# A change to a kernel

A Trainium2 kernel in Tile. Each change is traced through the code before it is run; then its result is given, and at the end why.

## The inputs

From the reference program:

~~~python
D_MODEL = 1024
BATCH = 1
SEQ = 256
DEPTH = 1
RET_HEADS = 8
RET_QK_DIM = 64
RET_V_DIM = 128
RET_CHUNK = 128
ROPE_BASE = 10000.0
MOBA_HEADS = 8
MOBA_HEAD_DIM = 64
MOBA_BLOCK = 256
MOBA_TOPK = 3
MOBA_Q_CHUNK = 32
REL_BUCKETS = 32
REL_MAX_DIST = 2048
PEER_HEADS = 8
PEER_N_KEYS = 128
PEER_N_EXPERTS = PEER_N_KEYS * PEER_N_KEYS
PEER_QUERY_DIM = 256
PEER_TOPK = 16
PEER_TOKEN_CHUNK = 128
NORM_EPS = 1e-6
NEG_INF = -1e30
RET_QK_W = RET_HEADS * RET_QK_DIM
RET_V_W = RET_HEADS * RET_V_DIM
MOBA_W = MOBA_HEADS * MOBA_HEAD_DIM
IN_SIZES = (RET_QK_W, RET_QK_W, RET_V_W, RET_V_W, MOBA_W, MOBA_W, MOBA_W, D_MODEL, D_MODEL)
IN_WIDTH = sum(IN_SIZES)
kernel_name = "hybrid_retention_moba_peer_layer"
_drawn_inputs = setup_inputs
def setup_inputs(seed: int = 0) -> dict:
    key = jax.random.key(seed)
    ks = jax.random.split(key, 14)
    f32 = jnp.float32
    nrm = lambda k, shape, scale: jax.random.normal(k, shape, f32) * scale
    return {
        "x": nrm(ks[0], (BATCH, SEQ, D_MODEL), 1.0),
        "mix_norm_g": 1.0 + nrm(ks[1], (DEPTH, D_MODEL), 0.1),
        "w_in": nrm(ks[2], (DEPTH, D_MODEL, IN_WIDTH), D_MODEL ** -0.5),
        "ret_w_branch": nrm(ks[3], (DEPTH, RET_V_W, D_MODEL), RET_V_W ** -0.5),
        "moba_q_gain": 1.0 + nrm(ks[4], (DEPTH, MOBA_HEAD_DIM), 0.1),
        "moba_k_gain": 1.0 + nrm(ks[5], (DEPTH, MOBA_HEAD_DIM), 0.1),
        "moba_w_branch": nrm(ks[6], (DEPTH, MOBA_W, D_MODEL), MOBA_W ** -0.5),
        "rel_bias": nrm(ks[7], (REL_BUCKETS, MOBA_HEADS), 0.5),
        "w_out": nrm(ks[8], (DEPTH, D_MODEL, D_MODEL), D_MODEL ** -0.5),
        "ffn_norm_g": 1.0 + nrm(ks[9], (DEPTH, D_MODEL), 0.1),
        "peer_w_q": nrm(ks[10], (DEPTH, D_MODEL, PEER_HEADS * PEER_QUERY_DIM), D_MODEL ** -0.5),
        "peer_sub_keys": nrm(ks[11], (DEPTH, PEER_HEADS, 2, PEER_N_KEYS, PEER_QUERY_DIM // 2), (PEER_QUERY_DIM // 2) ** -0.5),
        "peer_u": nrm(ks[12], (DEPTH, PEER_N_EXPERTS, D_MODEL), D_MODEL ** -0.5),
        "peer_v": nrm(ks[13], (DEPTH, PEER_N_EXPERTS, D_MODEL), D_MODEL ** -0.5),
    }
def setup_inputs(seed=0):
    import zlib
    import numpy as np
    out = dict(_drawn_inputs(seed))
    spreads = {}
    factors = {'moba_q_gain': 6.11,
     'moba_k_gain': 5.314,
     'ffn_norm_g': 8.0,
     'peer_w_q': 3.923,
     'peer_sub_keys': 3.931,
     'peer_u': 4.33,
     'peer_v': 3.913}
    for name, (base, spread) in spreads.items():
        noise = np.random.default_rng([zlib.crc32(name.encode()), seed]).standard_normal(out[name].shape)
        drawn = base * np.exp(spread * noise) if base else spread * noise
        out[name] = __import__('jax').numpy.asarray(drawn.astype(out[name].dtype))
    for name, factor in factors.items():
        out[name] = (out[name] * factor).astype(out[name].dtype)
    return out
~~~

## The kernel

This version passes the check below. Parts that the changes do not touch are left out, as marked.

~~~python
import math
from contextlib import ExitStack
from functools import partial
import numpy as np
import concourse.bass as bass
import concourse.tile as tile
from concourse import mybir
from concourse._compat import with_exitstack
F32 = mybir.dt.float32
F32R = mybir.dt.float32r
BF16 = mybir.dt.bfloat16
F16 = mybir.dt.float16
I16 = mybir.dt.int16
I32 = mybir.dt.int32
U32 = mybir.dt.uint32
AF = mybir.ActivationFunctionType
OP = mybir.AluOpType
AX = mybir.AxisListType
P = 128
S = 256
NT = S // P
D = 1024
KC = D // P
H = 8
NK = 128
NE = NK * NK
NG = 64
NXP = 16
NXG = 4
NXV = 1
NX = NXP * NXG
NA = S - NG - NX
ND = S - NG - NXP * NXV
RING = 6
GATHER_V = 0.65
GATHER = 1.04
GATHER_G = 1.14
RAWS = 6
AHEAD = 4
TAHEAD = 2
BUDGET_Q = 1.7
BUDGET = 1.5
GSTEP = 1.92
LAG_G = 2
SCRATCH = 88
TOPK = 16
HELD = [0, 1, 2, 8, 14, 21] + list(range(26, 62, 6)) + [61, 66]
HELD0 = 2
FOLD = 48
NPRE = 18
STEP = 7
PRE0 = 14
PERIOD = 3
TURN = ()
WARM = 8
GROW = 96
SK = 16
NP = H * TOPK
NJ = NP // 2
NU = NJ + NX
NV = NJ + NXP * NXV
PLAIN = [6 + 10 * i for i in range(6)]
EPS = 1e-6
NEG = -1e30
LOWEST = -3.4e38
CAND = [(0, 1, TOPK), (1, 1, 8), (2, 2, 5), (4, 4, 3), (8, 8, 1)]
COFF = np.concatenate([[0], np.cumsum([a * b for _, a, b in CAND])]).tolist()
NCAND = COFF[-1]
@with_exitstack
def layer_kernel(ctx, tc, x, mix_norm_g, w_in, ret_w_branch, moba_q_gain, moba_k_gain, moba_w_branch,
                 rel_bias, w_out, ffn_norm_g, peer_w_q, peer_sub_keys, peer_u, peer_v,
                 c_rope, c_decay, c_col, c_bucket, out, dbg=None):
    nc = tc.nc
    V, A, G, T = nc.vector, nc.scalar, nc.gpsimd, nc.tensor
    ctx.enter_context(tc.manual_schedule())
    cp = ctx.enter_context(tc.tile_pool(name="cp", bufs=1))
    rg = ctx.enter_context(tc.tile_pool(name="rg", bufs=1))
    hp_ = ctx.enter_context(tc.tile_pool(name="hp", bufs=1))
    psum = ctx.enter_context(tc.tile_pool(name="ps", bufs=1, space=bass.MemoryType.PSUM))
    dr = ctx.enter_context(tc.tile_pool(name="dr", bufs=1, space=bass.MemoryType.DRAM))
    def dump(name, t):
        if dbg is not None and name in dbg:
            nc.sync.dma_start(dbg[name], t)
    def acc(i):
        return psum.tile([P, 512], F32, name="acc", tag=f"acc{i}", bufs=2)
    def side():
        return psum.tile([P, 512], F32, name="side", bufs=4)
    raw_ring = rg.tile([P, RAWS, 1024], F32, name="raw_ring")
    raw_count = [0]
    def raw_tile(n=1):
        i = raw_count[0] % RAWS
        raw_count[0] += n
        assert i + n <= RAWS
        return raw_ring[:, i] if n == 1 else raw_ring[:, i:i + n]
    def hi_tile(dt=F32R):
        return rg.tile([P, 1024], dt, name="rhi_", tag="rhi", bufs=4)
    def lo_tile(dt=F32R):
        return rg.tile([P, 1024], dt, name="rlo_", tag="rlo", bufs=4)
    x_flat = x.rearrange("b s d -> (b s) d")
    out_flat = out.rearrange("b s d -> (b s) d")
    def row(src):
        return bass.AP(tensor=src.tensor, offset=src.offset, ap=[[0, P], [1, D]])
    tasks = []
    def add(gen, front=False):
        tasks.insert(0, gen) if front else tasks.append(gen)
    def advance(g):
        try:
            next(g)
            return True
        except StopIteration:
            tasks.remove(g)
            return False
    def pump(n=3):
        for g in list(tasks)[:n]:
            if g in tasks:
                advance(g)
    def finish(g):
        while g in tasks:
            advance(g)
    def split_to(hi, lo, src, engine=V):
        A.activation(hi, src, AF.Copy)
        engine.tensor_tensor(lo, src, hi.bitcast(F32), op=OP.subtract)
    def rsqrt_(pool, a, shape, name):
        y = pool.tile(shape, F32, name=name + "y", bufs=2)
        m = minus_half if len(shape) == 2 else minus_half.rearrange("p (a b) -> p a b", a=shape[1])
        G.tensor_tensor(y, a, m[:, :shape[1]], op=OP.pow)
        return y
    xt = cp.tile([P, NT, D], F32, name="xt", tag="b8")
    nc.sync.dma_start(xt[:, 0, :512], x_flat[:P, :512])
    nc.scalar.dma_start(xt[:, 0, 512:], x_flat[:P, 512:])
    h2 = cp.tile([P, D], F32, name="h2", tag="h2")
    r2 = cp.tile([P, NT], F32, name="r2")
    x1d = dr.tile([P, NT, D], F32, name="x1d")
    h2x = dr.tile([NX, D], F32, name="h2x")
    h2y = dr.tile([NXG, H, NXP, D], F32, name="h2y")
    eix = dr.tile([NXG, H, NXP, TOPK], I32, name="eix")
    gx = [dr.tile([NXG, H, NXP, TOPK], F32, name=f"gx{i}") for i in range(2)]
    hTf = cp.tile([P, KC, NA], F32, name="hTf", tag="hTf")
    hh = [hp_.tile([P, 4, S], F32R, name="hh", bufs=2) for _ in range(2)]
    hl = [hp_.tile([P, 4, S], F32R, name="hl", bufs=2) for _ in range(2)]
    turned = dr.tile([NPRE, P, D], F32, name="turned")
    ident = cp.tile([P, P], F32, name="ident")
    iota = cp.tile([P, P], F32, name="iota")
    minus_half = cp.tile([P, NT * H], F32, name="minus_half")
    c1 = ExitStack()
    ap = c1.enter_context(tc.tile_pool(name="ap", bufs=1, side="right"))
    wk = c1.enter_context(tc.tile_pool(name="wk", bufs=1, side="right"))
    def t4(shape, name, dt=F32):
        return wk.tile(shape, dt, name=name, tag="t4", bufs=3)
    def t2(shape, name):
        return wk.tile(shape, F32, name=name, tag="t2", bufs=4)
    pieces = []
    def unit(src, kc, n0, lhs, mode, epilogue, before=None):
        u = {"lhs": lhs, "kc": kc, "mode": mode, "epi": epilogue, "before": before, "o": None}
        for k0 in range(0, kc, 2):
            pieces.append((u, src, k0, n0))
    raws, splits = {}, {}
    def load(i):
        if i < len(pieces):
            u, src, k0, n0 = pieces[i]
            raws[i] = raw_tile()
            nc.sync.dma_start(raws[i].rearrange("p (k n) -> p k n", k=2),
                              src[k0 * P:(k0 + 2) * P, n0:n0 + 512].rearrange("(k p) n -> p k n", p=P))
    def cut(i, engine=V):
        if i < len(pieces):
            hi, lo = hi_tile(), lo_tile()
            split_to(hi, lo, raws.pop(i), engine)
            splits[i] = (hi, lo)
    def products(i):
        u, src, k0, n0 = pieces[i]
        hi, lo = splits.pop(i)
        kc = u["kc"]
        if k0 == 0:
            if u["before"]:
                u["before"]()
            u["o"] = [acc(i) for i in range(2)]
        o = u["o"]
        lh, ll = u["lhs"]
        def parts(j):
            k, n = k0 + j, slice(j * 512, (j + 1) * 512)
            return k, lh[k // 4][:, k % 4, :], ll[k // 4][:, k % 4, :], hi[:, n], lo[:, n]
        if u["mode"] == "nat":
            for t in range(NT):
                s = slice(t * P, (t + 1) * P)
                for j in range(2):
                    k, xh, xl, wh, wl = parts(j)
                    T.matmul(o[t], xh[:, s], wh, start=(k == 0), stop=False)
                    T.matmul(o[t], xh[:, s], wl, start=False, stop=False)
                    T.matmul(o[t], xl[:, s], wh, start=False, stop=(k == kc - 1))
        else:
            for j in range(2):
                k, xh, xl, wh, wl = parts(j)
                for b in range(4):
                    s = slice(b * P, (b + 1) * P)
                    d = o[b // 2][:, (b % 2) * S:(b % 2 + 1) * S]
                    T.matmul(d, wh[:, s], xh, start=(k == 0 and b % 2 == 0), stop=False, skip_group_check=True)
                    T.matmul(d, wh[:, s], xl, start=False, stop=False, skip_group_check=True)
                    T.matmul(d, wl[:, s], xh, start=False, stop=(k == kc - 1), skip_group_check=True)
        if k0 + 2 == kc:
            g = u["epi"](o)
            add(g, front=True)
            advance(g)
    jp = wk.tile([P, P], I32, name="jp")
    warm = wk.tile([P, 1], F32, name="warm")
    gain1 = ap.tile([P, D], F32, name="gain1", tag="b4a")
    ones = wk.tile([P, P], F32, name="ones")
    nc.scalar.dma_start(gain1[GROW:GROW + 1], mix_norm_g)
    nc.sync.dma_start(xt[:, 1, :], x_flat[P:, :])
    early = ([ap.tile([P, D], F32, name="eraw"), h2],
             [ap.tile([P, D], F32, name="eT"), hTf.rearrange("p k t -> p (k t)")[:, :D]])
    rb = ap.tile([33, H], F32, name="rb")
    rbl = ap.tile([32, H], F32, name="rbl")
    bk = t2([33, 384], "bk")
    bias = ap.tile([P, H, S], F32, name="bias", tag="b8d")
    skew = dr.tile([SK, H, 384], F32, name="skew")
    rope = ap.tile([P, NT, 2, 64], F32, name="rope")
    col = ap.tile([P, 2, H], F32, name="col")
    gain = ap.tile([P, 2], F32, name="gain")
    decay = ap.tile([P, H, P], F32, name="decay", tag="b4b")
    grow2 = ap.tile([P, D], F32, name="grow2")
    ss1 = wk.tile([P, NT], F32, name="ss1")
    ss2 = ap.tile([P, 2, NT], F32, name="ss2")
    def transposed(src, dst, t, scale=1.0):
        p = side()
        for c in range(4):
            T.transpose(p[:, c * P:(c + 1) * P], src[:, c * P:(c + 1) * P], ident)
        A.activation(dst[:, :, t * P:(t + 1) * P], p.rearrange("p (c q) -> p c q", c=4), AF.Copy, scale=scale)
    mqk = [ap.tile([P, 4, S], F32, name=f"mqk{i}", tag="b4" + "de"[i]) for i in range(2)]
    mv = ap.tile([P, NT, 512], F32, name="mv", tag="b4a")
    rqk = [ap.tile([P, 4, S], F32, name=f"rqk{i}", tag="b4" + "fg"[i]) for i in range(2)]
    rqdT = ap.tile([P, 4, P], F32, name="rqdT")
    kdec = ap.tile([P, 512], F32, name="kdec")
    rv = [ap.tile([P, D], F32, name=f"rv{i}", tag="b4" + "hi"[i]) for i in range(2)]
    kv = ap.tile([P, 4, S], F32, name="kv", tag="b4c")
    ret = ap.tile([P, NT, D], F32, name="ret")
    ah = [ap.tile([P, 4, S], F32R, name="ah")]
    al = [ap.tile([P, 4, S], F32R, name="al")]
    def qk_norm(which):
        def epi(o):
            ss = wk.tile([P, NT, H], F32, name="qkss", bufs=2)
# ... lines 241 to 260 left out
    def rotary(which):
        def epi(o):
# ... lines 263 to 277 left out
            x_ = 1 - which
            dst = kdec if which else t2([P, 512], "rqd")
            G.tensor_tensor(dst.rearrange("p (h d) -> p h d", h=H), rs[x_].rearrange("p (h d) -> p h d", h=H),
                            col[:, x_, :, None].to_broadcast([P, H, 64]), op=OP.mult)
# ... lines 282 to 284 left out
            for t in range(NT):
                transposed(rs[t], rqk[which], t)
                yield
            if not which:
                transposed(dst, rqdT, 0)
                yield
        return epi
    def copy_out(dst, j):
        def epi(o):
            for t in range(NT):
                A.activation(dst[t][:, 512 * j:512 * (j + 1)], o[t], AF.Copy)
            yield
        return epi
    def attention():
        ssum = wk.tile([P, NT, H], F32, name="ssum")
        for t in range(NT):
            w = (t + 1) * P
            pr = wk.tile([P, H, S], F32, name="pr")
# ... lines 303 to 315 left out
            sm = wk.tile([P, H], F32, name="smx")
# ... lines 317 to 321 left out
            rs = wk.tile([P, H], F32, name="rs")
# ... lines 323 to 325 left out
            for kt in range(t + 1):
# ... lines 327 to 334 left out
                for i in range(H):
                    h = 2 * (i % 4) + i // 4
                    T.matmul(po[:, h * 64:(h + 1) * 64], prT[:, i, :], mv[:, kt, h * 64:(h + 1) * 64],
                             start=(kt == 0 and i == 0), stop=(kt == t), skip_group_check=True)
            at = t2([P, 512], "at")
            for c in range(2):
# ... lines 341 to 351 left out
    def mv_epi(o):
        for t in range(NT):
            A.activation(mv[:, t, :], o[t], AF.Copy)
        add(att)
        yield
    def retention():
# ... lines 358 to 365 left out
        for t in range(NT):
# ... lines 367 to 377 left out
            st6 = wk.tile([P, H, 6], F32, name="st6")
            mvv = wk.tile([P, H, 2], F32, name="mvv")
            va = wk.tile([P, H], F32, name="va")
            nm = wk.tile([P, H], F32, name="nm")
            os_ = [side() for _ in range(2)]
            for c in range(2):
                for j in range(4):
                    h = 2 * j + c
                    T.matmul(os_[c][:, j * P:(j + 1) * P], st[:, 4 * c + j, :], rv[t][:, h * P:(h + 1) * P],
                             start=(j == 0), stop=(t == 0), skip_group_check=True)
            for j in range(4 if t else 0):
                for c in range(2):
                    b = slice(c * 64, (c + 1) * 64)
# ... lines 391 to 408 left out
    def rv_epi(o):
        for t in range(NT):
            A.activation(rv[t][:, 512:1024], o[t], AF.Copy)
        add(rtn)
        yield
    def gated():
        for t in range(NT):
            for q in range(2):
                p = side()
                for c in range(4):
                    k = 4 * q + c
                    T.transpose(p[:, c * P:(c + 1) * P], ret[:, t, k * P:(k + 1) * P], ident)
                split_to(rh[q][:, :, t * P:(t + 1) * P], rl[q][:, :, t * P:(t + 1) * P],
                         p.rearrange("p (c q) -> p c q", c=4))
                yield
# ... lines 424 to 440 left out
    def by_token(a):
        return a[:, :4, :].rearrange("p k t -> p (k t)").rearrange("p (t n) -> p t n", t=NT)
    def merge_gate(dst, j):
        def epi(o):
            if j == 0:
                for t in range(NT):
                    A.activation(by_token(dst)[:, t], o[t], AF.Sigmoid)
                return
            for b in range(2):
                k = 4 * j + 2 * b
                A.activation(dst[:, k:k + 2, :], o[b].rearrange("p (a t) -> p a t", a=2), AF.Sigmoid)
            yield
        return epi
    def branch_b(j):
        def epi(o):
            if j == 0:
                for t in range(NT):
                    V.tensor_tensor(by_token(sb)[:, t], by_token(sb)[:, t], o[t], op=OP.mult)
                return
            for b in range(2):
                k = 4 * j + 2 * b
                V.tensor_tensor(sb[:, k:k + 2, :], sb[:, k:k + 2, :], o[b].rearrange("p (a t) -> p a t", a=2),
                                op=OP.mult)
            yield
        return epi
# ... lines 466 to 486 left out
                split_to(mh[j][:, 2 * b:2 * b + 2, :], ml[j][:, 2 * b:2 * b + 2, :], m)
            yield
        return epi
    hTd_parts = []
    def residual(j):
        def epi(o):
            xg = []
            for t in range(NT):
                c = slice(512 * j, 512 * (j + 1))
                V.tensor_tensor(xt[:, t, c], xt[:, t, c], o[t], op=OP.add)
            for t in range(NT):
                c = slice(512 * j, 512 * (j + 1))
                a = t2([P, 512], "xg")
                V.tensor_tensor(a, xt[:, t, c], grow2[:, c], op=OP.mult)
                sq = t2([P, 512], "sq2")
                A.activation(sq, xt[:, t, c], AF.Square, accum_out=ss2[:, j, t:t + 1])
                xg.append(a)
            yield
            yield
            for t in range(NT):
                p = side()
                for c in range(4):
                    T.transpose(p[:, c * P:(c + 1) * P], xg[t][:, c * P:(c + 1) * P], ident)
                split_to(qk_h[j][:, :, t * P:(t + 1) * P], qk_l[j][:, :, t * P:(t + 1) * P],
                         p.rearrange("p (c q) -> p c q", c=4))
            if j == 0:
                return
            nc.gpsimd.dma_start(x1d, xt)
            V.tensor_tensor(ss2[:, 0], ss2[:, 0], ss2[:, 1], op=OP.add)
            V.tensor_scalar(ss2[:, 0], ss2[:, 0], 1.0 / D, EPS, op0=OP.mult, op1=OP.add)
            G.tensor_tensor(r2, ss2[:, 0], minus_half[:, :NT], op=OP.pow)
            yield
            V.scalar_tensor_tensor(h2, xt[:, 0, :], r2[:, 0:1], grow2, op0=OP.mult, op1=OP.mult)
            hn = t4([P, D], "hn2")
            V.scalar_tensor_tensor(hn, xt[:, 1, :], r2[:, 1:2], grow2, op0=OP.mult, op1=OP.mult)
            yield
            hp = t4([P, D], "hp")
            A.activation(hp.rearrange("p (k g i) -> p g k i", k=KC, g=4), hn.rearrange("p (g k i) -> p g k i", k=KC, g=4),
                         AF.Copy)
            for src, t0, n0, n in ((h2, NG, P, NA - P), (hn, 0, 0, P)):
                for q in range(2 if n else 0):
                    k = slice(4 * q, 4 * q + 4)
                    p = side()
                    for c in range(4):
                        T.transpose(p[:, c * P:(c + 1) * P], src.rearrange("p (i k) -> p k i", k=KC)[:, 4 * q + c], ident)
                    pv = p.rearrange("p (c q) -> p c q", c=4)[:, :, t0:t0 + n]
                    A.activation(hTf[:, k, n0:n0 + n], pv, AF.Copy)
                yield
            for q in range(2):
                p = side()
                for c in range(4):
                    T.transpose(p[:, c * P:(c + 1) * P], hp[:, (4 * q + c) * P:(4 * q + c + 1) * P], ident)
                hTd_parts.append(p)
            yield
            nc.gpsimd.dma_start(h2x, h2[P - NX:])
            nc.gpsimd.dma_start(h2[NG:], h2[:NG])
            yield
            for n in range(NXG):
                src = h2x[NXP * ((n - NXV) % NXG):][:NXP]
                nc.gpsimd.dma_start(h2y[n].rearrange("h i d -> i h d"), src[:, None, :].to_broadcast([NXP, H, D]))
                yield
        return epi
    def queries(q):
        def epi(o):
            qT = scratch[:, 4096:5120].rearrange("p (j t) -> p j t", j=4)
            for b in range(2):
                A.activation(qT[:, 2 * b:2 * b + 2, :], o[b].rearrange("p (a t) -> p a t", a=2), AF.Copy)
            yield
            if q == 0:
                yield
                yield
                assert sk_task not in tasks
            if q == 3:
                for c in range(TAHEAD):
                    transpose_u(c)
            for t in range(NT):
                p = side()
                for j in range(4):
                    T.matmul(p[:, j * P:(j + 1) * P], qT[:, j, t * P:(t + 1) * P], skT[:, 4 * q + j, :],
                             start=True, stop=True)
                n0 = 512 * (2 * q + t)
                s_sb = scratch[:, n0:n0 + 512].rearrange("p (j i) -> p j i", j=4)
                A.activation(s_sb, p.rearrange("p (j i) -> p j i", j=4), AF.Copy, scale=r2[:, t:t + 1])
                (chain if t == 0 else topk_rest).append(topk(t, q, s_sb))
            yield
        return epi
    att, rtn, gtd = attention(), retention(), gated()
    w0 = w_in[0]
    hx = (hh, hl)
    unit(w0, KC, 3072, hx, "nat", qk_norm(0))
    unit(w0, KC, 3584, hx, "nat", qk_norm(1))
    unit(w0, KC, 4096, hx, "nat", mv_epi)
    unit(w0, KC, 0, hx, "nat", rotary(0))
    unit(w0, KC, 512, hx, "nat", rotary(1))
    unit(w0, KC, 1024, hx, "nat", copy_out(rv, 0))
    unit(w0, KC, 1536, hx, "nat", rv_epi)
    sa = ap.tile([P, KC, S], F32, name="sa")
    sb = ap.tile([P, KC, S], F32, name="sb", tag="b8d")
    unit(w0, KC, 4608, hx, "nat", merge_gate(sa, 0))
    unit(w0, KC, 5120, hx, "T", merge_gate(sa, 1))
    unit(w0, KC, 5632, hx, "nat", merge_gate(sb, 0), before=lambda: finish(att))
    unit(w0, KC, 2048, hx, "nat", swish(0))
    unit(w0, KC, 2560, hx, "nat", swish(1))
    unit(w0, KC, 6144, hx, "T", merge_gate(sb, 1))
    rh = [ap.tile([P, 4, S], F32R, name=f"rh{i}", tag="b4" + "de"[i]) for i in range(2)]
    rl = [ap.tile([P, 4, S], F32R, name=f"rl{i}", tag="b4" + "fg"[i]) for i in range(2)]
    unit(moba_w_branch[0], 4, 0, (ah, al), "nat", branch_b(0))
    unit(moba_w_branch[0], 4, 512, (ah, al), "T", branch_b(1), before=lambda: finish(gtd))
    mh = [ap.tile([P, 4, S], F32R, name=f"mh{i}", tag="b4" + "hi"[i]) for i in range(2)]
    ml = [ap.tile([P, 4, S], F32R, name=f"ml{i}", tag="b4" + "ca"[i]) for i in range(2)]
    unit(ret_w_branch[0], KC, 0, (rh, rl), "nat", branch_a(0))
    unit(ret_w_branch[0], KC, 512, (rh, rl), "T", branch_a(1))
    unit(w_out[0], KC, 0, (mh, ml), "nat", residual(0))
    unit(w_out[0], KC, 512, (mh, ml), "nat", residual(1))
    n_mixer = len(pieces)
    qk_h = [hp_.tile([P, 4, S], F32R, name="hh", bufs=2) for _ in range(2)]
    qk_l = [hp_.tile([P, 4, S], F32R, name="hl", bufs=2) for _ in range(2)]
    for q in range(4):
        unit(peer_w_q[0], KC, 512 * q, (qk_h, qk_l), "T", queries(q))
    def load_rows(tab, c):
        r = raw_tile()
        nc.sync.dma_start(r, tab[0, c * P:(c + 1) * P, :])
        return r
    u_raw, u_T, v_raw, v_cut, w_cut = {}, {}, {}, {}, {}
    sk_at = n_mixer + 5
    def load_any(i):
        if sk_at <= i < sk_at + 2:
            r = raw_tile().rearrange("p (j i) -> p j i", j=H)
            nc.sync.dma_start(r, peer_sub_keys[0].rearrange("h c n d -> n (h c) d")[:, H * (i - sk_at):H * (i - sk_at + 1), :])
            sk_raw.append(r)
            return
        i -= 2 * (i >= sk_at)
        if i < len(pieces):
            load(i)
        elif i < len(pieces) + NK:
            c = i - len(pieces)
            if c in HELD:
                return
            if early_chunk(c):
                u_raw[c] = raw_tile()
                nc.sync.dma_start(u_raw[c], turned[c // STEP])
            elif c in TURN:
                u_raw[c] = raw_tile()
                load_quarters(nc.sync, u_raw[c], c)
            else:
                u_raw[c] = load_rows(peer_u, c)
        elif i < len(pieces) + 2 * NK:
            v_raw[i - len(pieces) - NK] = load_rows(peer_v, i - len(pieces) - NK)
    state = {"loaded": 3}
    sk_raw = []
    def load_to(i):
        while state["loaded"] < i + AHEAD + 2 * (i + AHEAD > sk_at):
            load_any(state["loaded"])
            state["loaded"] += 1
    def transpose_u(c):
        if c < NK and early_chunk(c):
            u_T[c] = u_raw.pop(c)
        elif c in TURN:
            r = u_raw.pop(c)
            u_T[c] = hi_tile(F32)
            for k in range(0, KC, 4):
                turn(u_T[c], r, slice(k, k + 4))
        elif c < NK:
            r = u_raw.pop(c)
            u_T[c] = hi_tile(F32)
            for q in range(2):
                p = side()
                for k in range(4):
                    T.transpose(p[:, k * P:(k + 1) * P], r.rearrange("p (i k) -> p k i", k=KC)[:, 4 * q + k], ident)
                A.activation(u_T[c][:, 512 * q:512 * (q + 1)], p, AF.Copy)
    def early_chunk(c):
        return c % STEP == STEP - 1 and c // STEP < NPRE
    def load_quarters(queue, dst, c):
        src = peer_u[0, c * P:(c + 1) * P, :].rearrange("(b a) (g d) -> g a b d", a=32, g=4)
        for g in range(4):
            queue.dma_start(dst[32 * g:32 * g + 32].rearrange("a (b d) -> a b d", b=4), src[g])
    def turn(dst, src, k):
        V.transpose(dst.rearrange("p (k b a) -> p b k a", k=KC, b=4)[:, :, k],
                    src.rearrange("p (b k i) -> p b k i", b=4, k=KC)[:, :, k])
    def early_turns(i):
        m, step = divmod(i - PRE0, PERIOD)
        if step == 0 and -1 <= m < NPRE - 1:
            load_quarters(nc.scalar, early[0][(m + 1) % 2], STEP * (m + 1) + STEP - 1)
        if 0 <= m < NPRE:
            if step < 2:
                turn(early[1][m % 2], early[0][m % 2], slice(4 * step, 4 * step + 4))
            if step == PERIOD - 1:
                nc.scalar.dma_start(turned[m], early[1][m % 2])
    G.iota(jp, pattern=[[1, P]], base=0, channel_multiplier=-1)
    G.memset(minus_half, -0.5)
    V.memset(ones, 1.0)
    A.activation(warm, minus_half[:, 0:1], AF.Square)
    V.tensor_scalar(ident, jp, 0.0, None, op0=OP.is_equal)
    V.memset(gain1[:GROW], 0.0)
    G.iota(iota, pattern=[[1, P]], base=0, channel_multiplier=0, allow_small_or_imprecise_dtypes=True)
    for i in range(3):
        load(i)
    nc.sync.dma_start(rbl, rel_bias)
    nc.sync.dma_start(bk, c_bucket)
    busy = side()
    for i in range(WARM):
        T.matmul(busy[:, i % 4 * P:(i % 4 + 1) * P], ident, ident, start=True, stop=True)
    grow1 = [acc(i) for i in range(2)]
    for q in range(2):
        T.matmul(grow1[q], ones[:GROW + 1], gain1[:GROW + 1, 512 * q:512 * (q + 1)], start=True, stop=True)
    hn1 = [t4([P, D], "hn") for _ in range(NT)]
    for t in range(NT):
        A.activation(hn1[t], xt[:, t, :], AF.Square, accum_out=ss1[:, t:t + 1])
    sides = []
    def factor(t):
        V.tensor_scalar(ss1[:, t:t + 1], ss1[:, t:t + 1], 1.0 / D, EPS, op0=OP.mult, op1=OP.add)
        return rsqrt_(wk, ss1[:, t:t + 1], [P, 1], "n")
    factors1 = [factor(0)]
    for t in range(NT):
        for q in range(2):
            c = slice(512 * q, 512 * (q + 1))
            V.scalar_tensor_tensor(hn1[t][:, c], xt[:, t, c], factors1[t], grow1[q], op0=OP.mult, op1=OP.mult)
            if not sides:
                factors1.append(factor(1))
            p = side()
            for k in range(4 * q, 4 * q + 4):
                T.transpose(p[:, (k % 4) * P:(k % 4 + 1) * P], hn1[t][:, k * P:(k + 1) * P], ident)
            sides.append(p.rearrange("p (c q) -> p c q", c=4))
    cut(0, G)
    for q in range(2):
        for t in range(NT):
            n = slice(t * P, (t + 1) * P)
            A.activation(hh[q][:, :, n], sides[2 * t + q], AF.Copy)
    for q in range(2):
        for t in range(NT):
            n = slice(t * P, (t + 1) * P)
            V.tensor_tensor(hl[q][:, :, n], sides[2 * t + q], hh[q][:, :, n].bitcast(F32), op=OP.subtract)
        cut(1 + q)
    def biases():
        V.memset(rb[32:33, :], NEG)
        V.tensor_copy(rb[0:32, :].rearrange("b (c i) -> b c i", c=2), rbl.rearrange("b (i c) -> b c i", c=2))
        yield
        yield
        p = side()
        T.matmul(p[:H, :384], rb, bk, start=True, stop=True)
        rr = wk.tile([H, 384], F32, name="rr")
        V.tensor_copy(rr, p[:H, :384])
        G.dma_start(skew.rearrange("p h j -> h p j"), rr[:, None, :].to_broadcast([H, SK, 384]))
        yield
        V.tensor_scalar(gain[:, 0:1], gain[:, 0:1], 0.125, None, op0=OP.mult)
        for _ in range(5):
            yield
        s_ = skew[:, :, :]
        for i in range(0, P, SK):
            G.dma_start(bias[i:i + SK], bass.AP(tensor=s_.tensor, offset=s_.offset + P - 1 - i,
                                                ap=[[H * 384 - 1, SK], [384, H], [1, S]]))
        yield
    nc.sync.dma_start(rope, c_rope.rearrange("(t p) a b -> p t a b", p=P))
    G.dma_start(col, c_col)
    for s in range(2):
        G.dma_start(gain[s * 64:(s + 1) * 64, 0:1], moba_q_gain.rearrange("a b -> b a"))
        G.dma_start(gain[s * 64:(s + 1) * 64, 1:2], moba_k_gain.rearrange("a b -> b a"))
    add(biases())
    for i in range(n_mixer + 3):
        load_to(i + 1)
        if i == 8:
            nc.sync.dma_start(decay, c_decay)
        if i == 12:
            nc.sync.dma_start(grow2, row(ffn_norm_g))
        cut(i + 3)
        products(i)
        early_turns(i)
        pump()
    while tasks:
        pump()
    dump("x1", xt)
    c1.close()
    wp = ctx.enter_context(tc.tile_pool(name="wp", bufs=1, side="right"))
    W = wp.tile([P, NK, ND], F32, name="W")
    scratch = W[:, SCRATCH:, :].rearrange("p c t -> p (c t)")
    tk = ctx.enter_context(tc.tile_pool(name="tk", bufs=1))
    ei = tk.tile([P, NT, NP], I32, name="ei")
    av = tk.tile([P, NJ + NX], F32, name="av")
    eg = tk.tile([P, NJ + NX], I32, name="eg")
    gg = tk.tile([P, NJ + NX], F32, name="gg")
    gates = tk.tile([P, NT, NP], F32, name="gates")
    i12f = tk.tile([P, NT, 2, NP], F32, name="i12f")
    oh_more = tk.tile([P, 2, 2, NK, 4], F16, name="oh_more")
    iota4 = tk.tile([P, NK, 4], F16, name="iota4")
    tI = tk.tile([P, NT, 2, P], F16, name="tI")
    tS = tk.tile([P, NT, P], F32, name="tS")
    tM = tk.tile([P, NT, 2, P], F16, name="tM")
    hTd = tk.tile([P, KC, NA], F32, name="hTd", tag="hx")
    for q in range(2):
        A.activation(hTd[:, 4 * q:4 * q + 4], hTd_parts[q].rearrange("p (c t) -> p c t", c=4), AF.Copy)
    skT = cp.tile([P, 2 * H, NK], F32, name="skT", tag="b8")
    def sub_keys():
        for q in range(4):
            p = side()
            for j in range(4):
                T.transpose(p[:, j * P:(j + 1) * P], sk_raw[q // 2][:, q % 2 * 4 + j, :], ident)
            A.activation(skT[:, 4 * q:4 * q + 4, :], p.rearrange("p (j i) -> p j i", j=4), AF.Copy)
            if q == 1:
                yield
    sk_task = sub_keys()
    add(sk_task)
    def top16(lanes):
        for vals, idx, src, tmp in lanes:
            V.max(vals[:, 0:8], src)
        for vals, idx, src, tmp in lanes:
            V.max_index(idx[:, 0:8], vals[:, 0:8], src)
        yield
        for vals, idx, src, tmp in lanes:
            V.match_replace(tmp, vals[:, 0:8], src, LOWEST)
        for vals, idx, src, tmp in lanes:
            V.max(vals[:, 8:16], tmp)
        for vals, idx, src, tmp in lanes:
            V.max_index(idx[:, 8:16], vals[:, 8:16], tmp)
    gs = {"n": 0, "u": 0, "dot": 0, "v": 0, "sum": 0, "rows": {}, "x": 0, "soft": False, "xdone": False, "later": [], "pace": GATHER}
    topk_rest = []
    ready = []
    v_order = [*range(NJ, NV), *range(NJ)]
    pick = tk.tile([P, 32], F32, name="pick")
    def x_rows(a, n):
        t0 = NG + (n - NXV) % NXG * NXP
        return a[t0:t0 + NXP, 0, :].rearrange("i (h k) -> i h k", k=TOPK)
    def topk(t, q, s_sb):
        v = tk.tile([P, 2, 2, TOPK], F32, name="tv", bufs=2)
        xi = tk.tile([P, 2, 2, TOPK], U32, name="tx", bufs=2)
        tmp = [scratch[:, 6144 + 128 * j:6272 + 128 * j] for j in range(2)]
        for i in range(2):
            for _ in top16([(v[:, j, i, :], xi[:, j, i, :], s_sb[:, 2 * i + j, :], tmp[j]) for j in range(2)]):
                yield 0.85
            yield 1.25
        xf = tk.tile([P, 2, 2, TOPK], F32, name="txf", bufs=2)
        V.tensor_copy(xf, xi)
        V.tensor_scalar(xf[:, 0], xf[:, 0], float(NK), None, op0=OP.mult)
        cand = []
        for n0, src in ((6400, v), (6528, xf)):
            dst = scratch[:, n0:n0 + 2 * NCAND].rearrange("p (h n) -> p h n", h=2)
            if src is xf:
                dst = tk.tile([P, 2, NCAND], I16, name="ce", bufs=2)
            for (i, a, b), n in zip(CAND, COFF):
                V.tensor_tensor(dst[:, :, n:n + a * b].rearrange("p h (a b) -> p h a b", a=a),
                                src[:, 1, :, None, :b].to_broadcast([P, 2, a, b]),
                                src[:, 0, :, i:i + a, None].to_broadcast([P, 2, a, b]), op=OP.add)
            cand.append(dst)
            yield 0.5
        cs, ce = cand
        ts_ = tk.tile([P, 2, TOPK], F32, name="ts_")
        ti = tk.tile([P, 2, TOPK], U32, name="ti")
        tf = tk.tile([P, 2, TOPK], F32, name="tf")
        ef = tk.tile([P, 2, TOPK], I16, name="ef")
        for _ in top16([(ts_[:, h, :], ti[:, h, :], cs[:, h, :], tmp[h][:, :NCAND]) for h in range(2)]):
            yield 0.55
        V.tensor_copy(tf, ti)
        yield 0.85
        for h in range(2):
            oh = scratch[:, 5120:5120 + TOPK * NCAND // 2].bitcast(I16).rearrange("p (k n) -> p k n", k=TOPK)
            V.tensor_tensor(oh, iota[:, None, :NCAND].to_broadcast([P, TOPK, NCAND]),
                            tf[:, h, :, None].to_broadcast([P, TOPK, NCAND]), op=OP.is_equal)
            yield 0.9
            V.tensor_tensor(oh, oh, ce[:, h, None, :].to_broadcast([P, TOPK, NCAND]), op=OP.mult)
            with nc.allow_low_precision("one term of each sum is not zero, an integer below 2 ** 14"):
                V.tensor_reduce(ef[:, h, :], oh, axis=AX.X, op=OP.add)
            yield 1.9
        sl = slice(2 * q * TOPK, 2 * (q + 1) * TOPK)
        e1 = ef.rearrange("p h k -> p (h k)")
        V.tensor_copy(ei[:, t, sl], e1)
        if t == 0:
            sg = slice(q * TOPK, (q + 1) * TOPK)
            lo_, up_ = slice(sl.start, sl.start + TOPK), slice(sl.start + TOPK, sl.stop)
# ... lines 854 to 860 left out
        i1i = tk.tile([P, 2 * TOPK], I32, name="i1i")
# ... lines 862 to 864 left out
        V.tensor_tensor(gates[:, t, sl].rearrange("p (h k) -> p h k", h=2), ts_,
                        ts_[:, :, 0:1].to_broadcast([P, 2, TOPK]), op=OP.subtract)
        if q == 3 and t == 0:
            after(2, partial(exponentials, 0))
            after(5, soften)
        yield 1.0
        if q == 3 and t:
            gs["pace"] = GATHER_G
            yield 2.0
# ... lines 874 to 877 left out
    def exponentials(t):
        A.activation(gates[:, t], gates[:, t], AF.Exp)
    def normalize(t):
        g = gates[:, t].rearrange("p (h k) -> p h k", h=H)
        sm = tk.tile([P, H], F32, name="sm")
        V.tensor_reduce(sm, g, axis=AX.X, op=OP.add)
        V.reciprocal(sm, sm)
        V.tensor_tensor(g, g, sm[:, :, None].to_broadcast([P, H, TOPK]), op=OP.mult)
        return g
    def soften():
        g = normalize(0)
        for a, b in ((gg[:NG, :NJ], 0), (gg[NG:, :NJ], 1)):
            dst = a.rearrange("p (q k) -> p q k", k=TOPK)
            src = g[:NG].rearrange("p (q b) k -> p q b k", b=2)[:, :, b]
            nc.gpsimd.dma_start(dst, src)
        for n in range(NXG):
            nc.gpsimd.dma_start(gx[0][n].rearrange("h i k -> i h k"), x_rows(gates, n))
        after(4, gates_x)
    chain = []
    def side_chain():
        while chain:
            g = chain.pop(0)
            yield from g
    credit = {"chain": 0.0, "gather": 0.0}
    def chain_step(us):
        credit["chain"] = min(credit["chain"], 0.0) + us
        while chain and credit["chain"] > 0:
            try:
                credit["chain"] -= next(chain[0])
            except StopIteration:
                chain.pop(0)
    def fetch(tab, j):
        n = gs["n"] % RING
        gs["n"] += 1
        r = tk.tile([P, D], F32, name="rows_", bufs=2) if n >= 4 else hp_.tile([P, D], F32, name="rows", tag=("hl", "hh")[n % 2], bufs=2)
        G.indirect_dma_start(out=r, out_offset=None, in_=tab,
                             in_offset=bass.IndirectOffsetOnAxis(ap=eg[:, j:j + 1], axis=0))
        gs["rows"][j] = r
    def gather(n):
        credit["gather"] += n
        while credit["gather"] >= 1:
            credit["gather"] -= 1
            gather_step()
    def dot_v(j, r, h):
        V.scalar_tensor_tensor(r, r, 1.0, h, op0=OP.mult, op1=OP.mult, accum_out=av[:, j:j + 1])
        gs["x"] += j >= NJ
# ... lines 924 to 927 left out
        def product():
            V.tensor_tensor(av[:, c], av[:, c], gg[:, c], op=OP.mult)
            nc.gpsimd.dma_start(gx[1].rearrange("n h i k -> (h i) n k"), av[:, c].rearrange("p (n k) -> p n k", n=NXG))
            after(2, back)
        def back():
            for n in range(NXV, NXG):
                nc.gpsimd.dma_start(x_rows(gates, n), gx[1][n].rearrange("h i k -> i h k"))
            gs["xdone"] = True
        after(2, product)
    def experts_x():
        nc.gpsimd.dma_start(eg[:, NJ:].rearrange("p (n k) -> p n k", n=NXG), eix.rearrange("n h i k -> (h i) n k"))
        def listed():
            ready[gs["u"]:gs["u"]] = range(NJ, NU)
        after(3, listed)
    def gates_x():
        nc.gpsimd.dma_start(gg[:, NJ:].rearrange("p (n k) -> p n k", n=NXG), gx[0].rearrange("n h i k -> (h i) n k"))
        gs["soft"] = True
    def after(n, f):
        gs["later"].append((n, f))
    def later():
        now, gs["later"] = gs["later"], []
        for n, f in now:
            f() if n <= 1 else after(n - 1, f)
    def gather_step():
        later()
        if gs["x"] == NX and gs["soft"]:
            weights_x()
        if gs["dot"] < NU:
            if gs["u"] < len(ready):
                fetch(peer_u[0], ready[gs["u"]])
                gs["u"] += 1
            elif gs["u"] == NU and NU - gs["dot"] + gs["v"] < RING:
                fetch(peer_v[0], v_order[gs["v"]])
                gs["v"] += 1
            if gs["dot"] < gs["u"] and (gs["u"] - gs["dot"] == RING - 1 or gs["u"] == NU):
                j = ready[gs["dot"]]
                r = gs["rows"].pop(j)
                h = h2 if j < NJ else h2r[(j - NJ) // TOPK]
                after(1, partial(dot_v, j, r, h))
                gs["dot"] += 1
# ... lines 968 to 975 left out
        if gs["sum"] < gs["v"] and (gs["v"] - gs["sum"] == RING or gs["v"] == NV):
            j = v_order[gs["sum"]]
            r = gs["rows"].pop(j)
            if j in (0, NJ):
                a = cp.tile([P, D], F32, name="vacc", tag="h2") if j == 0 else tk.tile([P, D], F32, name="accx", tag="hx")
                gs["acc" if j == 0 else "accx"] = a
                A.activation(a, r, AF.Copy, scale=av[:, j:j + 1])
            else:
                a = gs["acc" if j < NJ else "accx"]
                V.scalar_tensor_tensor(a, r, av[:, j:j + 1], a, op0=OP.mult, op1=OP.add)
            gs["sum"] += 1
# ... lines 987 to 990 left out
    def hold():
        n0, c = 1024 * (len(HELD) - len(held)), held.pop(0)
        u_raw[c] = W[:, HELD0:SCRATCH, :].rearrange("p c t -> p (c t)")[:, n0:n0 + D]
        nc.sync.dma_start(u_raw[c], peer_u[0, c * P:(c + 1) * P, :])
    for i in range(n_mixer + 3, len(pieces)):
        load_to(i + 1)
        if held and i > n_mixer + 4:
            hold()
        products(i)
# ... lines 1000 to 1008 left out
    def one_hots(oh_buf, t, k, n):
        hot = oh_more[:, n % 2]
        o2 = oh_buf[:, n % 3].rearrange("p (w i a) -> p w i a", w=2, a=4)
        o1 = oh_buf[:, 3, 512 * (n % 2):512 * (n % 2 + 1)].bitcast(BF16).rearrange("p (a i) -> p a i", a=4)
        shape = [P, 2, NK, 4]
        V.tensor_tensor(hot, iota4[:, None].to_broadcast(shape), tI[:, t, :, None, k:k + 4].to_broadcast(shape), op=OP.is_equal)
        V.tensor_tensor(o2, hot[:, 1:2].to_broadcast(shape), tM[:, t, :, None, k:k + 4].to_broadcast(shape), op=OP.mult)
        def factors():
            for j in range(4):
                A.activation(o1[:, j], hot[:, 0, :, j], AF.Copy, scale=tS[:, t, k + j:k + j + 1])
        return [(o2[:, 0, :, j], o2[:, 1, :, j], o1[:, j]) for j in range(4)], factors
    full = []
    def gates_finish():
        while full:
            gates_evac(*full.pop())
    def dense_gates():
        def columns(t):
# ... lines 1026 to 1028 left out
            g = tk.tile([P, 2, NA], F32, name="gl", bufs=2)
            s = slice(0, P) if t else slice(NG, NG + ND - NA)
            A.activation(tI[:, t, :, s], p[:, :2 * P].rearrange("p (j i) -> p j i", j=2)[:, :, s], AF.Copy)
            A.activation(g[:, 0, s], p[:, 2 * P:3 * P][:, s], AF.Copy)
            def parts():
                a, b, e = g[:, 0, s], g[:, 1, s], tS[:, t, s]
                V.tensor_scalar(e.bitcast(I32), a.bitcast(I32), 0x7F800000, None, op0=OP.bitwise_and)
                V.tensor_scalar(e, e, 2.0 ** -100, 2.0 ** -10, op0=OP.max, op1=OP.mult)
                V.tensor_scalar(b.bitcast(I32), e.bitcast(I32), -1.0, float(0x7F000000), op0=OP.mult, op1=OP.add)
                V.tensor_tensor(b, a, b, op=OP.mult)
                V.tensor_copy(tM[:, t, 0, s], b)
                V.tensor_tensor(tM[:, t, 1, s], b, tM[:, t, 0, s], op=OP.subtract)
            return parts
        oh_buf = cp.tile([P, 4, D], F16, name="oh_buf", tag="b8")
# ... lines 1043 to 1047 left out
        for n0 in range(0, ND + 4 * LAG_G, 4):
            gates_finish()
            if n0 == P - 8:
                while not gs["xdone"]:
                    gather_step()
                parts = columns(0)
            elif n0 == P - 4:
                parts()
            if len(built) == LAG_G or (n0 >= ND and built):
                n1, oh = built.pop(0)
                p = acc(1)
# ... lines 1059 to 1064 left out
            if n0 < ND:
                t, k0 = (1, n0) if n0 < P else (0, n0 - P + NG)
                built.append((n0, one_hots(oh_buf, t, k0, n0 // 4)))
            yield GSTEP
    def gates_evac(n0, p):
        w = W[:, :, n0:n0 + 4]
        c = tok["chunks"] if n0 < NA else 0
        if c < NK:
            A.activation(w[:, c:], p[:, c:], AF.Copy)
        if c:
            V.tensor_tensor(w[:, :c], p[:, :c], w[:, :c], op=OP.mult)
        tok["done"] = min(n0 + 4, NA)
    topk_all = list(chain)
    chain.append(dense_gates())
    def product_evac(c, p):
        n = tok["done"]
        w = W[:, c:c + 2, :]
        g = tk.tile([P, 2, NA], F32, name="gl", bufs=2)
        src = p[:, :2 * NA].rearrange("p (c t) -> p c t", c=2)
        tok["chunks"] = c + 2
        if n:
            A.activation(g[:, :, :n], src[:, :, :n], AF.Gelu)
            G.tensor_tensor(w[:, :, :n], w[:, :, :n], g[:, :, :n], op=OP.mult)
        if n < NA:
            A.activation(w[:, :, n:NA], src[:, :, n:], AF.Gelu)
    def cut_v(c):
        if c < NK:
            hi, lo = hi_tile(), lo_tile()
            split_to(hi, lo, v_raw.pop(c))
            v_cut[c] = (hi, lo)
    def cut_w(c):
        if c < NK:
            w = cw[:, c // 2 % 2]
            A.activation(w[:, :, :ND], W[:, c:c + 2, :], AF.Copy)
            V.tensor_tensor(w[:, :, ND:], W[:, c:c + 2, :], w[:, :, :ND].bitcast(F32), op=OP.subtract)
            w_cut[c] = w
    h2r = []
    def rows_x(n):
        if n < NXG:
            h2r.append(lo_tile(F32))
            nc.scalar.dma_start(h2r[n], h2y[n].rearrange("h i d -> (h i) d"))
    for c in range(NK):
# ... lines 1107 to 1109 left out
        transpose_u(c + TAHEAD)
        if c and c % 2 == 0:
            product_evac(c - 2, pa)
        if c == SCRATCH:
# ... lines 1114 to 1117 left out
        uT = u_T.pop(c)
        hT = hTd if c in TURN or early_chunk(c) else hTf
        for k in range(KC):
            n = c % 2 * NA
            T.matmul(pa[:, n:n + NA], uT[:, k * P:(k + 1) * P], hT[:, k], start=(c % 2 == 0 and k == 0),
                     stop=(k == KC - 1), skip_group_check=True)
        pump()
        if c < NK - 6 or gs["dot"] == NU and gs["v"] - gs["sum"] < RING - 1:
            gather(gs["pace"])
        chain_step(BUDGET)
        if c == NK - 4:
# ... lines 1129 to 1131 left out
            cw = cp.tile([P, 2, D], F32R, name="cw", tag="b8")[:, :, :4 * ND].rearrange("p s (c t) -> p s c t", c=2)
# ... lines 1133 to 1142 left out
    def block(b, c):
        vh, vl, w = cuts[c]
        n = slice(b * P, (b + 1) * P)
        if vl is None:
            T.matmul(o[b][:, :ND], vh[:, n], w, start=False, stop=False, skip_group_check=True)
            return
        T.matmul(o[b][:, :2 * ND], vh[:, n], w, start=(c == 0), stop=False, skip_group_check=True)
        T.matmul(o[b][:, :ND], vl[:, n], w[:, :ND], start=False, stop=(c == NK - 1), skip_group_check=True)
    cuts = {}
    for c in range(NK):
        load_to(len(pieces) + NK + c + 2)
        if (c + 2) // 2 not in PLAIN:
            cut_v(c + 2)
            if c % 2 == 0:
                cut_w(c + 2)
        if c // 2 in PLAIN:
            cuts[c] = (v_raw.pop(c), None, W[:, c, :])
        else:
            cuts[c] = (*v_cut.pop(c), w_cut[c - c % 2][:, c % 2])
        if c < NK - 2:
# ... lines 1163 to 1166 left out
        if c == FOLD:
# ... lines 1168 to 1172 left out
            rx = cp.tile([P, 2, P], F32, name="rx", tag="hTf")
# ... lines 1174 to 1176 left out
        if c == NK - 5:
            while gs["sum"] < NV:
                gather_step()
            r0 = tk.tile([P, D], F32, name="rows_", bufs=2)
            nc.gpsimd.dma_start(r0[:NG], x1d[:NG, 0, :])
            upper = hp_.tile([P, D], F32, name="rows", tag="hh", bufs=2)
            r1 = hp_.tile([P, D], F32, name="rows", tag="hh", bufs=2)
# ... lines 1184 to 1193 left out
    def add_up(b):
        t = back[b] = hp_.tile([P, 512], F32, name="turned", tag="hl", bufs=2)
        A.activation(t[:, :ND], o[b][:, ND:2 * ND], AF.Copy)
        V.tensor_tensor(t[:, :ND], t[:, :ND], o[b][:, :ND], op=OP.add)
    def turn_back(b):
# ... lines 1199 to 1210 left out
        if b in (3, 5, 7):
            d = slice({3: 0, 5: 512, 7: 768}[b], P * (b + 1))
            nc.sync.dma_start(out_flat[P:, d], r1[:, d])
            q = nc.scalar if b == 7 else nc.sync
            q.dma_start(out_flat[NG:P - NXP, d], r0b[:half, d])
    for b in range(KC):
# ... lines 1217 to 1245 left out
_INS = ["x", "mix_norm_g", "w_in", "ret_w_branch", "moba_q_gain", "moba_k_gain", "moba_w_branch", "rel_bias",
        "w_out", "ffn_norm_g", "peer_w_q", "peer_sub_keys", "peer_u", "peer_v"]
_TABLES = ["c_rope", "c_decay", "c_col", "c_bucket"]
_OUTS = [((1, 256, 1024), "float32")]
def kernel(**inputs):
# ... lines 1251 to 1256 left out
    for name in _INS + _TABLES:
        a = np.ascontiguousarray(tables[name] if name in tables else inputs[name])
        arrays[f"in_{name}_dram"] = a
        args.append(nc.dram_tensor(f"in_{name}_dram", a.shape, mybir.dt.from_np(a.dtype), kind="ExternalInput").ap())
    for i, (shape, dtype) in enumerate(_OUTS):
        dt = mybir.dt.from_np(np.dtype(dtype))
        args.append(nc.dram_tensor(f"out_{i}_dram", shape, dt, kind="ExternalOutput").ap())
# ... lines 1264 to 1268 left out
~~~

## The check

Each version is built for the chip and then run in the instruction-level simulator with its race detector on. The run must end, and the outputs must be finite and agree with the reference within bounds. A version can fail by a data race, a semaphore race, a deadlock, NaN or inf, wrong values, a read of memory that it has not written, or a refusal by the build. The simulator fills memory that was never written with NaN and refuses most reads of bytes that still belong to an earlier tile. Tile gives a tile its slot at its first write; tiles of one tag take their slots in the order in which the code first writes them, while other ready work may be reordered; a deadlock over slots is found when the kernel is built.

## Change 1, to the kernel above

~~~diff
--- before.py
+++ after.py
@@ -47,10 +47,9 @@
 HELD = [0, 1, 2, 8, 14, 21] + list(range(26, 62, 6)) + [61, 66]
 HELD0 = 2
 FOLD = 48
-NPRE = 18
-STEP = 7
-PRE0 = 14
-PERIOD = 3
+NPRE = 21
+STEP = 6
+STARTS = [14, 17, 20, 23, 26, 29, 32, 34, 36, 38, 40, 42, 45, 48, 51, 54, 57, 60, 63, 66, 69]
 TURN = ()
 WARM = 8
 GROW = 96
@@ -664,13 +663,15 @@
         V.transpose(dst.rearrange("p (k b a) -> p b k a", k=KC, b=4)[:, :, k],
                     src.rearrange("p (b k i) -> p b k i", b=4, k=KC)[:, :, k])
     def early_turns(i):
-        m, step = divmod(i - PRE0, PERIOD)
-        if step == 0 and -1 <= m < NPRE - 1:
-            load_quarters(nc.scalar, early[0][(m + 1) % 2], STEP * (m + 1) + STEP - 1)
-        if 0 <= m < NPRE:
-            if step < 2:
+        begun = [STARTS[0] - 3] + STARTS
+        if i in begun[:NPRE]:
+            m = begun.index(i)
+            load_quarters(nc.scalar, early[0][m % 2], STEP * m + STEP - 1)
+        for m in range(NPRE):
+            step = i - STARTS[m]
+            if step in (0, 1):
                 turn(early[1][m % 2], early[0][m % 2], slice(4 * step, 4 * step + 4))
-            if step == PERIOD - 1:
+            if i == min([STARTS[m] + 2] + [s - 1 for s in STARTS[m + 1:m + 2]]):
                 nc.scalar.dma_start(turned[m], early[1][m % 2])
     G.iota(jp, pattern=[[1, P]], base=0, channel_multiplier=-1)
     G.memset(minus_half, -0.5)
~~~

### Trace

1. The diff, in order.
 - Constants: NPRE goes 18 to 21 and STEP 7 to 6. PRE0 and PERIOD go, and STARTS, a list of iteration numbers, comes. NPRE sizes the DRAM tile `turned`; STEP and NPRE decide `early_chunk`, and so `load_any`, `transpose_u` and the choice of `hTd` or `hTf`.
 - `early_turns`, loads: `begun` decides when `load_quarters` fills `early[0][m % 2]` (`eraw` or `h2`).
 - `early_turns`, turns: `V.transpose` into `early[1][m % 2]` (`eT` or the first D columns of `hTf`) at STARTS[m] and one later.
 - `early_turns`, store: `turned[m]` on the scalar queue at a `min` of two iterations.
 No PSUM bank or pool tag is renamed.

2. Count of STARTS. 14, 17, 20, 23, 26, 29, 32 are seven; 34, 36, 38, 40, 42 make twelve; 45, 48, 51, 54, 57, 60, 63, 66, 69 make twenty-one. This equals NPRE, so `STARTS[m]` stays in range. No printed line still names PRE0 or PERIOD.

3. Does every start fall inside the loop? Pieces before `n_mixer`: 13 units on `w0` of 4 pieces (52), two `moba_w_branch` units of 2 (56), two `ret_w_branch` units of 4 (64), two `w_out` units of 4 (72). The loop `range(n_mixer + 3)` runs i = 0..74. The last turn is at 69 and 70. The last store is at `min([71])`, since `STARTS[21:22]` is empty. All 21 blocks are written.

4. Loads. `begun` is [11, 14, 17, ..., 69], and `begun[:21]` ends at 66. Block 0 loads at 11, block 1 at 14, block 20 at 66. So block m loads at STARTS[m-1] and is turned at STARTS[m]. The old code gave the same for m = 0: i = 11 yields m = -1, step 0. Values are distinct, so `index` is unambiguous. The rows are chunk 6m + 5; for m = 20 that is 125, below 128.

5. Can a load overwrite a raw buffer still to be turned? Block m uses the buffer of m-2, whose turns are issued at STARTS[m-2] and +1. The smallest gap is 2: block 8 loads `eraw` at STARTS[7] = 34, and block 6 was turned at 32 and 33. The load comes later in the code, so Tile's WAR tracking makes it wait. At i = 34 the turn of block 7 reads `h2`, the other buffer. No turn is left reading a newer block.

6. Does a store precede its second half-turn? Short gap, m = 6: `min([34, 33])` = 33; at i = 33 step is 1, and the turn of k 4..7 is written above the store in the same trip. Long gap, m = 0: `min([16, 16])` = 16, turns at 14 and 15. Mixed, m = 11: `min([44, 44])` = 44, turns at 42, 43. Block m+2 first writes the same `eT` buffer at least four iterations after block m starts, behind the store. The store reads bytes that V just wrote and Tile places that wait, so a store at the same i costs ACT queue time only.

7. Does the wait of ACT's queue on V close a cycle? In the printed code the store depends on V instructions above it, and those depend on loads issued one start earlier. Every dependency points backward in the code, including the WAR against stores of m-2. No cycle is visible from these lines.

8. `h2` and `hTf` are borrowed longer. Odd blocks use them; the last is m = 19, loaded at 63, turned at 66 and 67, stored at `min([68, 68])` = 68. The layer's own `h2` is written by `residual(1)`, whose epilogue begins in `products(71)` and reaches `V.scalar_tensor_tensor(h2, ...)` only after further yields. The `hTf` copy comes later still. Both come after 68; the write of `h2` is tracked against the turns' reads, and the `hTf` copy against the store's read. The first D columns of `hTf` are 8 * 128 = 1024, all of it, and all are rewritten: q = 0 and 1 each fill four k over 128 tokens.

9. `eraw` and `eT` serve block 20 until i = 71. They sit in pool `ap`, closed by `c1.close()` after the loop; `W` then takes that side. The store of `turned[20]` is an accessor on which the release of `eT` depends, so the first writes to W wait for it. `eraw` is last read at 70.

10. Does writer meet reader in `turned`? Writer: block m is chunk 6m + 5. Reader: `early_chunk(c)` is c % 6 == 5 and c // 6 < 21, which gives 5, 11, ..., 125, and the load takes `turned[c // STEP]`; 5 gives 0, 125 gives 20. The earliest read is at load index 88 + 5 + 2 = 95. The mixer loop's last call, `load_to(75)`, stops below 75 + 4 + 2 = 81. All stores, the last at i = 71, are therefore ahead of every read in the code, and DRAM tiles are tracked.

11. Could a held chunk now be an early one? `load_any` returns for HELD before testing `early_chunk`, while `transpose_u` tests early first, so a clash would hand an unturned block to `hTd` and give wrong values. HELD is 0, 1, 2, 8, 14, 21, 26, 32, 38, 44, 50, 56, 61, 66. Modulo 6: 0, 1, 2, 2, 2, 3, then 2 six times, then 1, 0. None is 5. The sets are disjoint.

12. The raw ring. An early chunk's `u_T` is the ring slot itself, read by the matmuls at iteration c rather than at c - 2. The loop's load call is in lines 1107 to 1109, left out. The ring distance it gives does not depend on STEP, and HELD chunks take no slot, which only lengthens the distance. Old early chunks such as 83, 90 and 118 lived with no held chunk nearby, the tightest case; new ones such as 71 or 77 meet the same distance. Other chunks release their slot earlier.

13. Rotating tags. Early chunks take neither `hi_tile` nor `side()`, so three more of them mean fewer first writes on `rhi` and `side`; live `rhi` tiles are at most those of c..c+2 against 4 slots. `hTd` shares tag `hx` with `accx`, so its last reader matters: 7 * 18 - 1 = 125 before, 6 * 21 - 1 = 125 now. The pacing of `gather` is counted in c, untouched by STEP. The last reader has not moved.

14. Layout and values. `load_quarters`, `turn` and the permuted `hp` behind `hTd` are unchanged, and every early chunk uses `hTd` on both sides. A transpose moves values exactly. All NA = 128 tokens are in `hTd`. Sums per chunk may order differently, in fp32 only.

15. Space. `turned` grows to 21 * 128 * 4096 bytes, about 11 MB of DRAM, small against HBM. SBUF does not grow.

16. Weighing. No fault was met. The riskiest new access is the store at the second half-turn's own iteration (m = 6..10), closed by the turn standing above the store and by Tile's RAW wait; next is the HELD/early clash, closed by the residues of step 11. What remains is the unseen load distance in the chunk loop. The forecast is a pass.

Verdict before the run: it passes the check (chance of passing: 93 in 100).

### Result

The version passed the check. It also gave the right result on a Trainium2 chip.

## Why change 1 passed

A near version produced NaN or inf:

~~~text
NonfiniteError: turned_88 has 131072 nan elements, 100%
~~~

From that version to this one:

~~~diff
--- before.py
+++ after.py
@@ -672,5 +672,5 @@
             if step in (0, 1):
                 turn(early[1][m % 2], early[0][m % 2], slice(4 * step, 4 * step + 4))
-            if step == (1 if i + 1 in STARTS else 2) and not (step == 2 and i in STARTS):
+            if i == min([STARTS[m] + 2] + [s - 1 for s in STARTS[m + 1:m + 2]]):
                 nc.scalar.dma_start(turned[m], early[1][m % 2])
     G.iota(jp, pattern=[[1, P]], base=0, channel_multiplier=-1)
~~~

The easiest place to break is the store of each turned block. `early_chunk` sends 21 chunks to `turned[c // STEP]`, and the store in `early_turns` is the only printed write of that DRAM tile. The iteration for the store must exist for gaps of 3 and of 2 in STARTS. `if i == min([STARTS[m] + 2] + [s - 1 for s in STARTS[m + 1:m + 2]])` yields exactly one iteration for every m: 16 for block 0, 33 for block 6, 44 for block 11, 71 for block 20. The second half-turn is never later, and at 33 it stands above the store.

The near version's condition loses the gap-3 blocks. For block 0 at i = 16, `i + 1` is 17 and is in STARTS, so step 1 is demanded while step is 2; at i = 15 step 2 is demanded while step is 1. Blocks 0 to 5 and 11 to 19, fifteen in all, are never stored; only 6 to 10 and 20 are. The message's 131072 NaN elements are 128 * 1024, one whole block of `turned`, likely the first read, block 0 for chunk 5. The rule comes from the check's statement: memory never written holds NaN.

The trace in hindsight. The forecast was right. Step 6 decided it: it evaluates the `min` for a long gap, a short gap and block 11, and step 3 adds block 20, so every block's store exists. Step 10 matches writer to reader, and step 11 keeps HELD apart from the early chunks. 

Step 16 named the store's place beside the second half-turn as riskiest; the near run shows that the store's existence was the sharper risk, which steps 3 and 6 had covered. Step 12 rested on left-out load lines, and the run settles that doubt for this version, as it does the queue cycle asked about in step 7.

To carry over. When a regular period becomes a list of starts with unequal gaps, evaluate the store's condition for each gap length and for the last entry, and check that every block the reader fetches is stored exactly once, after its last write.
